# A change to a kernel

A Trainium2 kernel in raw Bass. Each change is traced through the code before it is run; then its result is given, and at the end why.

## The inputs

From the reference program:

~~~python
D_MODEL = 1024
BATCH = 1
SEQ = 128
DEPTH = 2
DEC_BATCH = 1
DEC_SEQ = 256
PAST_LEN = 128
GRID_W = 64
GDN_HEADS = 4
GDN_DK = 128
GDN_DV = 128
GDN_W = GDN_HEADS * GDN_DV
SHORT_CONV = 5
GDN_CHUNK = 64
GLA_HEADS = 4
GLA_DK = 64
GLA_DV = 128
GLA_KW = GLA_HEADS * GLA_DK
GLA_VW = GLA_HEADS * GLA_DV
GLA_RANK = 16
GLA_TAU = 16.0
GLA_CHUNK = 64
DIFF_HEADS = 4
DIFF_DH = 64
DIFF_VD = 2 * DIFF_DH
DIFF_QW = DIFF_HEADS * 2 * DIFF_DH
DIFF_VW = DIFF_HEADS * DIFF_VD
Q_BLOCK = 128
ROPE_THETA = 10000.0
MIX_W = 512
N_BRANCH = 3
N_EXPERTS = 16
N_GROUPS = 4
GROUP_SIZE = N_EXPERTS // N_GROUPS
TOP_K = 2
D_FF = 512
ALPHA = (2 * DEPTH) ** 0.25
BETA_INIT = (8 * DEPTH) ** -0.25
EPS = 1e-6
IN_SIZES = (3 * GDN_W, GDN_W, 2 * GDN_HEADS, 2 * GDN_HEADS,
            GLA_KW, GLA_KW, GLA_VW, GLA_VW, 2 * GLA_RANK,
            DIFF_QW, DIFF_QW, DIFF_VW, N_BRANCH * D_MODEL)
IN_SPLITS = tuple(sum(IN_SIZES[:i + 1]) for i in range(len(IN_SIZES) - 1))
D_IN = sum(IN_SIZES)
~~~

The reference program's inputs, by name, type and shape:

~~~text
x_prompt: float32 [1, 128, 1024]
x_sample: float32 [1, 256, 1024]
c: float32 [1, 1024]
state_gdn: float32 [1, 2, 2, 4, 128, 128]
state_gla: float32 [1, 2, 2, 4, 64, 128]
cache_k: float32 [1, 2, 128, 4, 128]
cache_v: float32 [1, 2, 128, 4, 128]
c_ctx: float32 [1024]
w_mod: float32 [2, 1024, 6144]
b_mod: float32 [2, 6144]
w_in: float32 [2, 1024, 8240]
gdn_conv: float32 [2, 5, 1536]
gdn_a_log: float32 [2, 2, 4]
gdn_dt_bias: float32 [2, 2, 4]
gdn_norm: float32 [2, 128]
gla_w_gate: float32 [2, 2, 16, 256]
gla_b_gate: float32 [2, 2, 256]
gla_norm: float32 [2, 128]
diff_lambda: float32 [2, 4, 64]
diff_norm: float32 [2, 128]
w_branch: float32 [2, 3, 512, 1024]
w_out: float32 [2, 1024, 1024]
ln_g: float32 [2, 2, 1024]
ln_b: float32 [2, 2, 1024]
router_w: float32 [1024, 16]
router_b: float32 [16]
exp_w_gate: float32 [2, 16, 1024, 512]
exp_w_up: float32 [2, 16, 1024, 512]
exp_w_down: float32 [2, 16, 512, 1024]
~~~

## The kernel

This version passes the check below. Parts that the changes do not touch are left out, as marked.

~~~python
from contextlib import ExitStack
import concourse.bass as bass
import numpy as np
from concourse import mybir
F32 = mybir.dt.float32
U32 = mybir.dt.uint32
ALU = mybir.AluOpType
ACT = mybir.ActivationFunctionType
AX = mybir.AxisListType
P = 128
D = 1024
KC = D // P
DEPTH = 2
SEQ, DEC = 128, 256
T = (SEQ + DEC) // P
TOK = T * P
H = 4
W5 = 512
# ... lines 19 to 21 left out
DH = 64
PAST = 128
KEYS = DEC + PAST
TAPS = 5
E = 16
NG = 4
ALPHA = (2 * DEPTH) ** 0.25
EPS = 1e-6
# ... lines 30 to 32 left out
CW = TOK + 2
# ... lines 34 to 36 left out
SLOTS = 64
MORE = TOK * 2 // SLOTS
JOBS = E + MORE + 2
PAIRS_MAX = (E + MORE) // 2
# ... lines 41 to 43 left out
def lam_init(l):
    return 0.8 - 0.6 * float(np.exp(-0.3 * l))
# ... lines 46 to 70 left out
    for half, where in enumerate((pos // 64, pos % 64)):
# ... lines 72 to 75 left out
    at, where = 0, {}
# ... lines 77 to 80 left out
def program(nc, a, consts, y_prompt, y_sample, new_gdn, new_gla, new_k, new_v):
    order, place, dense_end = [], {}, []
    _, cwhere = constants()
    with ExitStack() as ctx:
        def sb(name, width, parts=P):
            return ctx.enter_context(nc.sbuf_tensor(name, [parts, width], F32))
        sems = {}
        def sem(name):
            if name not in sems:
                sems[name] = ctx.enter_context(nc.semaphore(name))
            return sems[name]
# ... lines 92 to 103 left out
        wsmall = sb("wsmall", DEPTH * KC * 48)
        convrow = sb("convrow", DEPTH * P, 12 * TAPS)
        convc = sb("convc", 12 * TAPS)
# ... lines 107 to 113 stand in the diff
        otok = sb("otok", T * W5)
        shared = sb("shared", 13312)
# ... lines 116 to 118 left out
        lnp, mtmp = tail[:, 0:2 * D], tail[:, 2 * D:]
# ... lines 120 to 122 left out
        u_att = proj
# ... lines 124 to 127 left out
        def c(name, a0=None, a1=None):
            at, w = cwhere[name]
            return cst[:, at + (a0 or 0):at + (w if a1 is None else a1)]
        def fan(ap, n):
            return ap.unsqueeze(1).broadcast_to([ap.shape[0], n, ap.shape[-1]])
        def wide(ap, w):
            return ap.unsqueeze(2).broadcast_to([ap.shape[0], ap.shape[1], w])
        xv = x[:, :].rearrange("p (t d) -> p t d", t=T)
# ... lines 136 to 140 left out
        ot = qkvp[:, 0:12 * TOK].rearrange("p (m t) -> p m t", m=12)
# ... lines 142 to 149 left out
        dqv = late[:, 0:T * W5].rearrange("p (t w) -> p t w", t=T)
# ... lines 151 to 153 left out
        ov = otok[:, :].rearrange("p (t w) -> p t w", t=T)
# ... lines 155 to 158 left out
        htok = proj[:, 0:T * D].rearrange("p (t d) -> p t d", t=T)
        hot = qkvp[:, 0:384].rearrange("p (t u s) -> p t u s", t=T, u=2)
# ... lines 161 to 171 stand in the diff
        chunk_end = {}
        def take(pe, key):
            b = turn[0] % 7
            turn[0] += 1
            if filled[b]:
                pe.wait_ge(bank_free[b], filled[b])
            filled[b] += 1
            fills[key] = (b, filled[b], 0)
            return banks[b], bank_full[b]
        def full(eng, key, e=None):
            b, n, turn_ = fills[key]
            eng.wait_ge(bank_full[b], n if e is None else e * turn_ + n)
            return banks[b], bank_free[b]
        def drained(eng, key, e=None, back=0):
            b, n, turn_ = fills[key]
            eng.wait_ge(bank_free[b], n - back * turn_ if e is None else e * turn_ + (n - back * turn_))
        def arrived(eng, key, e=None):
# ... lines 189 to 218 left out
            return col(1030 + 8 * p, 8)
# ... lines 220 to 231 stand in the diff
            b = EXPERT_BANKS[name]
            eng.wait_ge(sem(f"expert_{name}_full"), n * len(b) + (k + 1))
            return banks[b[k]], sem(f"expert_{name}_free")
        def used(eng, name, n, k=0):
            ahead = len(EXPERT_BANKS["back"]) if name == "back" else 0
            eng.wait_ge(sem(f"expert_{name}_free"), n * len(EXPERT_BANKS[name]) + (k + 1 + ahead))
# ... lines 238 to 249 stand in the diff
            act.wait_ge(sem("conv_done"), l * 12 + m + 1)
# ... lines 251 to 256 left out
        def branch_root(act, l, br):
            act.wait_ge(sem("branch_var"), l * 3 + br + 1)
            act.activation(col(SS, 12), col(SS, 12), ACT.Sqrt).then_inc(sem("branch_std"), 1)
        def branch_ot(act, l, br):
            for h in range(H):
                ps, free = full(act, ("ot", l, br, h))
                act.activation(ot[:, br * 4 + h, :], ps[:, 0:TOK], ACT.Copy).then_inc(free, 1)
# ... lines 264 to 267 left out
        def _(pe):
# ... lines 269 to 310 left out
            def mod_columns(l, j):
                drained(pe, ("modrow", l, j))
                if j % 6 == 0 and l * 2 + j // 6:
                    pe.wait_ge(sem("mod_out"), l * 2 + j // 6)
                for b in range(4):
                    at = (l * 48 + j * 4 + b) * 2
                    mm = pe.matmul(mod_bank[:, at:at + 2], mrow[:, b * P:(b + 1) * P], c("mod_sum"), start=True, stop=True)
                if j % 6 == 5:
                    mm.then_inc(sem("mod_done"), 1)
            def gate_rows(l, which):
                pe.wait_ge(sem("mod_out"), l * 2 + which + 1)
# ... lines 322 to 332 left out
            for l in range(DEPTH):
# ... lines 334 to 554 left out
                mod_columns(l, 10)
                mod_rows(l, 11)
                slot = arrived(pe, ("dq", l, 0))
# ... lines 558 to 568 stand in the diff
                    ps, ready = take(pe, ("kt", l, t))
# ... lines 570 to 575 left out
                    for h in range(H):
# ... lines 577 to 614 stand in the diff
                                           start=(i == 0), stop=(i == len(tiles_k) - 1))
                        mm.then_inc(ready, 1)
                if l + 1 < DEPTH:
# ... lines 618 to 682 left out
                first_slot = dense_end[l] % RING
# ... lines 684 to 690 stand in the diff
                    return ring[:, slot * CHUNK_W:(slot + 1) * CHUNK_W].rearrange("p (u k n) -> p u k n", u=2, k=4)
# ... lines 692 to 742 left out
                hidden(before, "gate", 0)
                hidden(before, "up", 2)
                gather(before + 1)
# ... lines 746 to 751 stand in the diff
                    output(n)
# ... lines 753 to 778 left out
                pe.sem_inc(sem("experts_done"), 1)
        @block.sync
        def _(sp):
# ... lines 782 to 812 left out
            def pair_used(j, q):
                if j == 0:
                    sp.wait_ge(sem("expert_up_full"), q + 1)
                elif j in (1, 2):
                    sp.wait_ge(sem("expert_out_full"), q * 2 + j)
                elif j == 4:
                    sp.wait_ge(sem("expert_gate_full"), q + 1)
                else:
                    sp.wait_ge(sem("expert_chunk_used"), q * 2 + (1 if j == 3 else 2))
            def reusable(n):
                full(sp, chunk_end[order[n]])
            for l in range(DEPTH):
# ... lines 825 to 830 left out
                    load(order[n])
# ... lines 832 to 841 stand in the diff
                               for u in range(2)]
# ... lines 843 to 846 left out
            sp.wait_ge(sem("experts_done"), DEPTH)
        @block.gpsimd
        def _(pool):
            steps = [0]
            def link(ins):
                steps[0] += 1
                ins.then_inc(sem("pool_steps"), 1)
                pool.wait_ge(sem("pool_steps"), steps[0])
# ... lines 855 to 882 left out
            for l in range(DEPTH):
                if l:
                    pool.wait_ge(sem("experts_done"), l)
                for at in (0, 130, 388):
                    ins = pool.memset(qk[:, :, at:at + 2], 0.0)
# ... lines 888 to 971 left out
                pool.memset(u_att[:, 0:2 * W5], 0.0).then_inc(sem("dq_zeroed"), 1)
# ... lines 973 to 979 left out
            pool.wait_ge(sem("x_ready"), DEPTH * 2 * T)
            pool.dma_start(y_prompt[0], xv[:, 0, :]).then_inc(sem("outputs"), 16)
            pool.dma_start(y_sample[0].rearrange("(t p) d -> p t d", p=P), xv[:, 1:3, :]).then_inc(sem("outputs"), 16)
            pool.wait_ge(sem("outputs"), 16 * (2 * DEPTH + 2))
            pool.wait_ge(sem("kv_out"), 32 * DEPTH)
            pool.wait_ge(sem("gla_out"), 64 * DEPTH)
        @block.scalar
        def _(act):
            steps = [0]
            def link(ins):
                steps[0] += 1
                ins.then_inc(sem("act_steps"), 1)
                act.wait_ge(sem("act_steps"), steps[0])
# ... lines 993 to 998 stand in the diff
                elif l:
                    act.wait_ge(sem("x_ready"), l * 2 * T)
                for half in range(2):
                    for cond in range(2):
                        ps, free = full(act, ("modg", l, which, half, cond))
                        act.activation(gatev[:, cond, half * W5:(half + 1) * W5], ps[:, :], ACT.Copy).then_inc(free, 1)
# ... lines 1005 to 1008 left out
            def mod_rows_in(l, j):
                ps, free = full(act, ("modrow", l, j))
                act.activation(mrow[:, :], ps[:, :], ACT.Copy).then_inc(free, 1)
            for l in range(DEPTH):
# ... lines 1013 to 1075 left out
                for t in range(T):
                    ps, _ = full(act, ("glog", l, t))
# ... lines 1078 to 1085 left out
                for p in range(3):
# ... lines 1087 to 1101 left out
                    for hh in range(2):
                        ins = act.activation(gl_qz[hh * 64:hh * 64 + 64, hh * W5:(hh + 1) * W5], ps[hh * 64:hh * 64 + 64, :], ACT.Copy)
                    ins.then_inc(free, 1)
                    ps, free = full(act, ("k_in", l, p))
                    act.activation(gl_k, ps[:, :], ACT.Copy).then_inc(free, 1)
                    ps, free = full(act, ("q_dec", l, p))
                    act.activation(gl_dec, ps[:, :], ACT.Copy).then_inc(free, 1)
# ... lines 1109 to 1111 left out
                for name, v in (("dq", dqv), ("dk", dkv), ("dv", dvv)):
                    for t in range(T):
                        ps, free = full(act, (name, l, t))
                        act.activation(v[:, t, :], ps[:, :], ACT.Copy).then_inc(free, 1)
# ... lines 1116 to 1118 left out
                act.activation(col(LAM, 2), col(LAM, 2), ACT.Exp).then_inc(sem("lam_exp"), 1)
# ... lines 1120 to 1152 stand in the diff
                branch_ot(act, l, 2)
                for s in range(3):
                    for half in range(2):
# ... lines 1156 to 1162 left out
                        if s == half == 0 and l + 1 < DEPTH:
                            mod_rows_in(l + 1, 5)
                for k in range(KC):
# ... lines 1166 to 1179 stand in the diff
                        act.activation(xg[:, half * W5:(half + 1) * W5], ps[:, :], ACT.Copy).then_inc(free, 1)
# ... lines 1181 to 1183 left out
                def turned_in(q):
                    ps, free = made(act, "turned", q)
                    act.activation(ht, ps[:, :], ACT.Copy).then_inc(free, 1)
                def choice_in(q):
                    ps, free = made(act, "choice", q)
                    act.activation(hott, ps[:, 0:TOK], ACT.Copy).then_inc(free, 1)
                def output_in(q):
                    for half in range(2):
                        ps, free = made(act, "out", q, half)
                        act.activation(oe[:, half * W5:(half + 1) * W5], ps[:, :], ACT.Copy).then_inc(free, 1)
                tokens_in(before)
                gate_silu(before)
# ... lines 1196 to 1201 stand in the diff
                    gate_silu(n + 1)
                    tokens_in(n + 2)
# ... lines 1204 to 1210 stand in the diff
            def link(ins):
# ... lines 1212 to 1237 stand in the diff
                for k in range(KC):
                    ps, free = full(dve, ("xt", l, which, k))
                    dve.tensor_scalar(xtv[:, k, 0:SEQ], ps[:, 0:SEQ], modv[:, l, scale + k, 0:1], modv[:, l, shift + k, 0:1],
# ... lines 1241 to 1243 left out
            def finish(l, br):
# ... lines 1245 to 1248 left out
                dve.tensor_scalar(col(SS, 12), col(SS, 12), 1.0 / P, EPS, ALU.mult, ALU.add).then_inc(sem("branch_var"), 1)
# ... lines 1250 to 1259 left out
            def mod_out(l, which):
                dve.wait_ge(sem("mod_done"), l * 2 + which + 1)
                at = l * 48 + which * 24
                dve.tensor_tensor(modt[:, 2 * at:2 * at + 48].rearrange("p (i c) -> p i c", c=2),
                                  mod_bank[:, 2 * at:2 * at + 48].rearrange("p (i c) -> p i c", c=2),
                                  wide(bcol[:, at:at + 24], 2), ALU.add).then_inc(sem("mod_out"), 1)
# ... lines 1266 to 1272 left out
            for l in range(DEPTH):
# ... lines 1274 to 1279 left out
                for m in range(12):
# ... lines 1281 to 1285 left out
                    for k in range(1, TAPS):
                        ins = dve.scalar_tensor_tensor(out=tmp, in0=qk[:, m, k:k + CW], scalar=convc[:, 12 * k + m:12 * k + m + 1],
# ... lines 1288 to 1316 left out
                for p, tiles in enumerate(PAIRS):
                    for d, t in enumerate(tiles):
# ... lines 1319 to 1321 left out
                        for h in range(H):
                            ins = dve.tensor_scalar(gd(d, "dt", h), ps[:, h * P:(h + 1) * P], col(GC + at + h, 1), 0.0,
# ... lines 1324 to 1352 left out
                    for d, t in enumerate(tiles):
# ... lines 1354 to 1356 left out
                        ins = dve.tensor_tensor(h4(gd(d, "y")), h4(vtok[:, t, :]), wide(col(BETA + at, 4), P), ALU.mult)
# ... lines 1358 to 1410 left out
                for p, tiles in enumerate(PAIRS):
                    for name, src, key in (("q_in", 0, "gla_rel"), ("k_in", 256, "gla_rel"), ("q_dec", 0, "gla_sum"), ("k_tail", 256, "gla_tail")):
                        drained(dve, (key, l, p))
                        for d, t in enumerate(tiles):
                            w = gl(name)[:, d * 256:(d + 1) * 256]
                            ins = dve.tensor_tensor(w, w, gqkv[:, t, src:src + 256], ALU.mult)
# ... lines 1417 to 1432 left out
                    for step in range(2):
                        for d, t in enumerate(tiles):
# ... lines 1435 to 1437 left out
                            dve.tensor_tensor(ov[tok, t, :], ov[tok, t, :], ps[tok, :], ALU.add).then_inc(free, 1)
# ... lines 1439 to 1445 left out
                            for hp in range(2):
                                for hh in range(2):
                                    rr, cc = slice(hh * 64, hh * 64 + 64), slice(hp * 256 + hh * P, hp * 256 + hh * P + P)
                                    g0 = (d * 2 + hp) * 2 + ch
                                    ins = dve.scalar_tensor_tensor(out=s[rr, cc], in0=s[rr, cc], scalar=gla_gt(p)[rr, g0:g0 + 1],
                                                                   in1=ps[rr, cc], op0=ALU.mult, op1=ALU.add)
# ... lines 1452 to 1464 stand in the diff
                        drained(dve, (name, l, t))
# ... lines 1466 to 1470 left out
                        for j in range(2):
                            for r in range(2):
                                link(dve.tensor_tensor(tp5[:, :, r, j, :],
                                                       s5[:, :, r, 1 - j, :],
                                                       fan(sin[:, r, j, :], 8), ALU.mult))
                        s8 = s.rearrange("p (g w) -> p g w", g=8)
# ... lines 1477 to 1510 stand in the diff
                    for t in range(T):
                        for half in range(2):
# ... lines 1513 to 1518 left out
                            else:
                                dve.tensor_tensor(tmp, mg[:, t, cut], ps[:, :], ALU.mult).then_inc(free, 1)
                                drained(dve, ("branch", l, s, t, half))
                                ins = dve.tensor_tensor(mix[:, t, cut], mix[:, t, cut], tmp, ALU.add)
                                if s == 2 and t == T - 1 and half == 1:
                                    ins.then_inc(sem("mixed"), 1)
# ... lines 1525 to 1529 left out
                for half in range(2):
                    for t in range(T):
                        cut = slice(half * W5, (half + 1) * W5)
                        ps, free = full(dve, (("outl", half), l, t))
# ... lines 1534 to 1539 stand in the diff
                drained(dve, ("router", l))
                dve.wait_ge(sem("router_in"), 32)
                link(dve.tensor_tensor(col(bi, 48).rearrange("p (t e) -> p t e", t=T), col(sc, 48).rearrange("p (t e) -> p t e", t=T),
# ... lines 1543 to 1552 left out
                    link(dve.tensor_tensor(b3, b3, fan(c("before"), n), ALU.mult))
# ... lines 1554 to 1571 left out
                dve.tensor_scalar(chosen, col(sc, 48), 0.0, None, ALU.is_gt).then_inc(sem("chosen"), 1)
# ... lines 1573 to 1576 left out
                link(dve.tensor_scalar(places[:, :, 0:E], col(bi, 48).rearrange("p (t e) -> p t e", t=T), -1.0, None, ALU.add))
# ... lines 1578 to 1616 stand in the diff
                        e = bass.ds(experts[u], 1)
                        dve.tensor_copy(gsel[:, :, u:u + 1], gates[:, :, e])
                        ins = dve.tensor_tensor(hot[:, :, u, :], fan(c("slots")[:, bass.ds(firsts[u], SLOTS)], T),
                                                places[:, :, e].broadcast_to([P, T, SLOTS]), ALU.is_equal)
                    ins.then_inc(sem("hot"), 1)
                def weigh(q):
                    dve.wait_ge(sem("hot"), q + (l + 1))
                    for u in range(2):
                        ins = dve.tensor_tensor(hotg[:, :, u, :], hot[:, :, u, :], wide(gsel[:, :, u], SLOTS), ALU.mult)
                    ins.then_inc(sem("hot_gated"), 1)
# ... lines 1627 to 1630 left out
                def add(q):
                    for k in range(2 * T):
                        ycut = yacc[:, k // 2, k % 2 * W5:(k % 2 + 1) * W5]
                        added(dve, q, k)
                        ps, free = made(dve, "back", q, k)
# ... lines 1636 to 1641 stand in the diff
                multiply(before)
                with dve.Fori(0, turns) as i:
                    n = i + before
# ... lines 1645 to 1656 left out
                drained(dve, ("modg", l, 1, 1, 1))
# ... lines 1658 to 1663 stand in the diff
        "diff_norm", "w_branch", "w_out", "ln_g", "ln_b", "router_w", "router_b", "exp_w_gate", "exp_w_up", "exp_w_down"]
_OUTS = [("y_prompt", (1, SEQ, D)), ("y_sample", (1, DEC, D)), ("new_gdn", (1, DEPTH, 2, H, P, P)),
         ("new_gla", (1, DEPTH, 2, H, GLA_DK, P)), ("new_k", (1, DEPTH, SEQ, H, P)), ("new_v", (1, DEPTH, SEQ, H, P))]
# ... lines 1667 to 1679 left out
~~~

## The check

Each version is built for the chip and then run in the instruction-level simulator with its race detector on. The run must end, and the outputs must be finite and agree with the reference within bounds. A version can fail by a data race, a semaphore race, a deadlock, NaN or inf, wrong values, a read of memory that it has not written, or a refusal by the build. The simulator fills memory that was never written with NaN and refuses most reads of bytes that still belong to an earlier tile.

## Change 1, to the kernel above

~~~diff
--- before.py
+++ after.py
@@ -107,7 +107,7 @@
         par = sb("par", DEPTH * 656)
         wgate = sb("wgate", DEPTH * W5, 33)
         lrt = sb("lrt", TOK, 33)
-        small = sb("small", 1060 + 2 + 2 * T)
+        small = sb("small", 1060 + 2 + 3 * T)
         s_gdn = sb("s_gdn", DIR * W5)
         s_gla = sb("s_gla", 2 * DIR * W5)
         qkvp = sb("qkvp", 12 * 390)
@@ -161,11 +161,11 @@
         hotg = qkvp[:, 384:768].rearrange("p (t u s) -> p t u s", t=T, u=2)
         xg, ag, hact, ht = late[:, 0:1024], late[:, 1024:1536], late[:, 1536:2048], late[:, 2048:2560]
         oe, hott = late[:, 2560:3584], late[:, 3584:3968]
-        jobs = ctx.enter_context(nc.sbuf_tensor("jobs", [1, 3 * JOBS + 2], mybir.dt.int32))
+        jobs = ctx.enter_context(nc.sbuf_tensor("jobs", [1, 3 * JOBS + 1 + DEPTH], mybir.dt.int32))
         def col(at, n):
             return small[:, at:at + n]
         BETA, GG, GC, TOTC, EGC, ETOT, ETAIL, BEGC = (24 * n for n in range(8))
-        AB, EXPA, LAM, LPROD, SS, RS, NM, SUMP, RP, ST, MV, RTR, GSEL = 192, 216, 224, 228, 360, 376, 392, 396, 400, 404, 428, 440, 1062
+        AB, EXPA, LAM, LPROD, SS, RS, NM, SUMP, RP, ST, MV, RTR, GSEL, NMR = 192, 216, 224, 228, 360, 376, 392, 396, 400, 228, 428, 440, 1062, 1068
         filled = [0] * 8
         fills = {}
         turn = [0]
@@ -220,12 +220,13 @@
         dk_all = u_att[:, 1024:3072].rearrange("p (h k) -> p h k", h=H)
         def dq_z(s, h):
             return u_att[:, s * W5 + h * P:s * W5 + (h + 1) * P]
-        def dp(s):
-            return u_att[:, 3584 + s * KEYS:3584 + (s + 1) * KEYS]
+        def dp(n, s):
+            at = 3072 + (n % 2 * 2 + s) * KEYS
+            return u_att[:, at:at + KEYS]
         def dw(i):
-            return u_att[:, 4352 + i * KEYS:4352 + (i + 1) * KEYS]
+            return u_att[:, 4608 + i * KEYS:4608 + (i + 1) * KEYS]
         def dwt(i):
-            return u_att[:, 5120 + i * KEYS:5120 + (i + 1) * KEYS]
+            return u_att[:, 5376 + i * KEYS:5376 + (i + 1) * KEYS]
         EXPERT_BANKS = dict(out=(0, 1), gate=(2,), up=(3,), gather=(4, 5), turned=(6,), back=(7, 0, 1, 2, 3, 4),
                             choice=(5,))
         def made(eng, name, n, k=0):
@@ -238,12 +239,14 @@
         def added(eng, n, k):
             eng.wait_ge(sem("expert_back_free"), n * len(EXPERT_BANKS["back"]) + (k + 1))
         W_AT, X_AT, S_AT, TURNS_AT, BEFORE_AT = 0, JOBS, 2 * JOBS, 3 * JOBS, 3 * JOBS + 1
-        def listed(eng, l):
+        def before_layer(eng, l):
+            if l == 0:
+                return 0
+            eng.wait_ge(sem("jobs_listed"), l)
+            return eng.value_load(jobs[0:1, BEFORE_AT + l:BEFORE_AT + l + 1], min_val=E // 2, max_val=l * PAIRS_MAX)
+        def turns_of(eng, l):
             eng.wait_ge(sem("jobs_listed"), l + 1)
-            turns = eng.value_load(jobs[0:1, TURNS_AT:TURNS_AT + 1], min_val=E // 2 - 1, max_val=PAIRS_MAX - 1)
-            if l == 0:
-                return turns, 0
-            return turns, eng.value_load(jobs[0:1, BEFORE_AT:BEFORE_AT + 1], min_val=E // 2, max_val=PAIRS_MAX)
+            return eng.value_load(jobs[0:1, TURNS_AT:TURNS_AT + 1], min_val=E // 2 - 1, max_val=PAIRS_MAX - 1)
         def level_count(l, p, d, v):
             return ((l * 3 + p) * LEVELS + v) * DIR + d + 1
         def silu(act, l, m):
@@ -558,11 +561,11 @@
                 tokens_product("dq", l, lambda k: ring_in[slot][:, k, :])
                 chunk_end["dq", l, 0] = ("dq", l, T - 1)
                 finish_branch(l, 1)
+                mod_columns(l, 11)
                 for name in ("dk", "dv"):
                     slot = arrived(pe, (name, l, 0))
                     tokens_product(name, l, lambda k: ring_in[slot][:, k, :])
                     chunk_end[name, l, 0] = (name, l, T - 1)
-                mod_columns(l, 11)
                 if l + 1 < DEPTH:
                     mod_rows(l + 1, 0)
                 for t in range(T + 1):
@@ -577,38 +580,38 @@
                         src = ckv[:, h * P:(h + 1) * P] if t == T else dkv[:, t, h * P:(h + 1) * P]
                         mm = pe.transpose(ps[:, h * P:(h + 1) * P], src, c("ident"))
                     mm.then_inc(ready, 1)
-                for t in range(T):
-                    ps, ready = take(pe, ("qt", l, t))
-                    if t == 0:
-                        drained(pe, ("dq", l, 0))
-                    for h in range(H):
-                        mm = pe.transpose(ps[:, h * P:(h + 1) * P], dqv[:, t, h * P:(h + 1) * P], c("ident"))
-                    mm.then_inc(ready, 1)
-                    lo, hi = (0, P) if t == 0 else (P, P + KEYS)
-                    tiles_k = [0] if t == 0 else [1, 2, 3]
-                    for hh in range(H + 1):
-                        if hh < H:
-                            for s in range(2):
-                                ps, ready = take(pe, ("sc", l, t, hh, s))
-                                if hh == 0 and s == 0:
-                                    drained(pe, ("qt", l, t))
-                                    drained(pe, ("kt", l, T))
-                                pe.matmul(ps[:, 0:hi - lo], dq_z(s, hh), dk_all[:, hh, :][:, lo:hi],
-                                          start=True, stop=True).then_inc(ready, 1)
-                        if l + 1 < DEPTH and hh == 1:
+                for m in range(T * H + 1):
+                    if m < T * H:
+                        t, h = divmod(m, H)
+                        if h == 0:
+                            ps, ready = take(pe, ("qt", l, t))
+                            if t == 0:
+                                drained(pe, ("dq", l, 0))
+                            for hh in range(H):
+                                mm = pe.transpose(ps[:, hh * P:(hh + 1) * P], dqv[:, t, hh * P:(hh + 1) * P], c("ident"))
+                            mm.then_inc(ready, 1)
+                        lo, hi = (0, P) if t == 0 else (P, P + KEYS)
+                        for s in range(2):
+                            ps, ready = take(pe, ("sc", l, m, s))
+                            if h == 0 and s == 0:
+                                drained(pe, ("qt", l, t))
+                                drained(pe, ("kt", l, T))
+                            pe.matmul(ps[:, 0:hi - lo], dq_z(s, h), dk_all[:, h, :][:, lo:hi],
+                                      start=True, stop=True).then_inc(ready, 1)
+                        if l + 1 < DEPTH and h == 1:
                             mod_columns(l + 1, t)
                             mod_rows(l + 1, t + 1)
-                        if hh == 0:
-                            continue
-                        h = hh - 1
-                        n = (l * T + t) * H + h
-                        ps, ready = take(pe, ("wt", l, t, h))
+                    if m:
+                        t, h = divmod(m - 1, H)
+                        n = l * T * H + m - 1
+                        tiles_k = [0] if t == 0 else [1, 2, 3]
+                        ps, ready = take(pe, ("wt", n))
                         pe.wait_ge(sem("attn_weights"), n + 1)
                         for i in range(len(tiles_k)):
                             mm = pe.transpose(ps[:, i * P:(i + 1) * P], dw(n % 2)[:, i * P:(i + 1) * P], c("ident"))
                         mm.then_inc(ready, 1)
-                        ps, ready = take(pe, ("att", l, t, h))
-                        drained(pe, ("wt", l, t, h))
+                        ps, ready = take(pe, ("att", n))
+                        drained(pe, ("wt", n))
                         for i, kt in enumerate(tiles_k):
                             val = ckv[:, W5 + h * P:W5 + (h + 1) * P] if kt == 3 else dvv[:, kt, h * P:(h + 1) * P]
                             mm = pe.matmul(ps[:, 0:P], dwt(n % 2)[:, i * P:(i + 1) * P], val,
@@ -684,7 +687,7 @@
                 for b in range(7):
                     pe.wait_ge(bank_free[b], filled[b])
                 pe.wait_ge(sem("mod_out"), min(l * 2 + 3, DEPTH * 2))
-                turns, before = listed(pe, l)
+                before = before_layer(pe, l)
                 def chunk(q, j):
                     pe.wait_ge(sem(f"expert_chunk{j % RING}_in"), q * 64 + 32 * (j // RING + 1))
                     slot = (first_slot + j) % RING
@@ -746,6 +749,7 @@
                 turned(before)
                 used(pe, "gather", before + (l + 1), 1)
                 choice(before)
+                turns = turns_of(pe, l)
                 with pe.Fori(0, turns) as i:
                     n = i + before
                     added(pe, n, 2)
@@ -832,10 +836,11 @@
                 for j in range(RING):
                     reusable(dense_end[l] - RING + j)
                     load_pair(l, j, (0, 1))
-                turns, before = listed(sp, l)
+                before = before_layer(sp, l)
                 for j in range(RING, 6):
                     pair_used(j, before)
                     load_pair(l, j, (0, 1))
+                turns = turns_of(sp, l)
                 with sp.Fori(0, turns) as i:
                     n = i + before
                     experts = [sp.value_load(jobs[0:1, bass.ds(i * 2 + (W_AT + 2 + u), 1)], min_val=0, max_val=E - 1)
@@ -993,6 +998,13 @@
             def root(at, n, name, k):
                 act.wait_ge(sem(name + "_var"), k)
                 act.activation(col(at, n), col(at, n), ACT.Sqrt).then_inc(sem(name + "_std"), 1)
+            def centre(l, which):
+                n = l * 2 + which
+                root(RS, T, "ln", n + 1)
+                act.wait_ge(sem("ln_factors"), n + 1)
+                for t in range(T):
+                    act.activation(xv[:, t, :], xv[:, t, :], ACT.Identity, bias=col(NMR + t, 1), scale=col(RS + t, 1))\
+                        .then_inc(sem("ln_centred"), 1)
             def gates_out(l, which):
                 if which:
                     drained(act, (("outl", 1), l, T - 1))
@@ -1120,33 +1132,36 @@
                 for t in range(T + 1):
                     ps, free = full(act, ("kt", l, t))
                     act.activation(dk_all[:, :, t * P:(t + 1) * P], ps[:, :].rearrange("p (h i) -> p h i", h=H), ACT.Copy).then_inc(free, 1)
-                for t in range(T):
-                    ps, free = full(act, ("qt", l, t))
-                    if t == 0:
-                        act.wait_ge(sem("dq_zeroed"), l + 1)
-                    else:
-                        full(act, ("sc", l, t - 1, H - 1, 1))
-                    for s in range(2):
-                        ins = act.activation(u_att[s * 64:s * 64 + 64, s * W5:(s + 1) * W5], ps[s * 64:s * 64 + 64, :], ACT.Copy)
-                    ins.then_inc(free, 1)
-                    nk = P if t == 0 else KEYS
-                    for hh in range(H + 1):
-                        if hh < H:
-                            n = (l * T + t) * H + hh
+                for m in range(T * H + 1):
+                    if m < T * H:
+                        t, h = divmod(m, H)
+                        n = l * T * H + m
+                        if h == 0:
+                            ps, free = full(act, ("qt", l, t))
+                            if t == 0:
+                                act.wait_ge(sem("dq_zeroed"), l + 1)
+                            else:
+                                full(act, ("sc", l, m - 1, 1))
                             for s in range(2):
-                                ps, free = full(act, ("sc", l, t, hh, s))
-                                act.wait_ge(sem("neg_max"), 2 * n + s + 1)
-                                act.activation(dp(s)[:, 0:nk], ps[:, 0:nk], ACT.Exp, bias=col(NM + s, 1), scale=DH ** -0.5,
-                                               accum_out=col(SUMP + s, 1)).then_inc(free, 1)
-                        if l + 1 < DEPTH and hh == 1:
+                                ins = act.activation(u_att[s * 64:s * 64 + 64, s * W5:(s + 1) * W5], ps[s * 64:s * 64 + 64, :], ACT.Copy)
+                            ins.then_inc(free, 1)
+                        nk = P if t == 0 else KEYS
+                        if n > 1:
+                            act.wait_ge(sem("attn_weights"), n - 1)
+                        for s in range(2):
+                            ps, free = full(act, ("sc", l, m, s))
+                            act.wait_ge(sem("neg_max"), 2 * n + s + 1)
+                            act.activation(dp(n, s)[:, 0:nk], ps[:, 0:nk], ACT.Exp, bias=col(NM + n % 2 * 2 + s, 1), scale=DH ** -0.5,
+                                           accum_out=col(SUMP + n % 2 * 2 + s, 1)).then_inc(free, 1)
+                        if l + 1 < DEPTH and h == 1:
                             mod_rows_in(l + 1, t + 1)
-                        if hh:
-                            n = (l * T + t) * H + hh - 1
-                            ps, free = full(act, ("wt", l, t, hh - 1))
-                            if n > 1:
-                                m = n - 2
-                                full(act, ("att", m // (T * H), m // H % T, m % H))
-                            act.activation(dwt(n % 2)[:, 0:nk], ps[:, 0:nk], ACT.Copy).then_inc(free, 1)
+                    if m:
+                        n = l * T * H + m - 1
+                        nk = P if m <= H else KEYS
+                        ps, free = full(act, ("wt", n))
+                        if n > 1:
+                            full(act, ("att", n - 2))
+                        act.activation(dwt(n % 2)[:, 0:nk], ps[:, 0:nk], ACT.Copy).then_inc(free, 1)
                 if l + 1 < DEPTH:
                     mod_rows_in(l + 1, 4)
                 branch_root(act, l, 2)
@@ -1166,14 +1181,14 @@
                     ps, free = full(act, ("mixt", l, k))
                     act.activation(xtv[:, k, :], ps[:, 0:TOK], ACT.Copy).then_inc(free, 1)
                 gates_out(l, 1)
-                root(RS, T, "ln", l * 2 + 1)
+                centre(l, 0)
                 ps, free = full(act, ("router", l))
                 act.activation(col(RTR, 48), ps[:, 0:48], ACT.Sigmoid).then_inc(free, 1)
                 for t in range(T):
                     for half in range(2):
                         ps, free = full(act, ("htok", l, t, half))
                         act.activation(htok[:, t, half * W5:(half + 1) * W5], ps[:, :], ACT.Copy).then_inc(free, 1)
-                turns, before = listed(act, l)
+                before = before_layer(act, l)
                 def tokens_in(q):
                     for half in range(2):
                         ps, free = made(act, "gather", q + l, half)
@@ -1196,6 +1211,7 @@
                 tokens_in(before + 1)
                 turned_in(before)
                 choice_in(before)
+                turns = turns_of(act, l)
                 with act.Fori(0, turns) as i:
                     n = i + before
                     output_in(n)
@@ -1204,7 +1220,7 @@
                     turned_in(n + 1)
                     choice_in(n + 1)
                 output_in(turns + before)
-                root(RS, T, "ln", l * 2 + 2)
+                centre(l, 1)
         @block.vector
         def _(dve):
             steps = [0]
@@ -1212,26 +1228,31 @@
                 steps[0] += 1
                 ins.then_inc(sem("dve_steps"), 1)
                 dve.wait_ge(sem("dve_steps"), steps[0])
+            def statistics(t, half):
+                ins = dve.bn_stats(col(ST + t * 12 + half * 6, 6), xv[:, t, half * W5:(half + 1) * W5])
+                link(ins)
             def layer_norm(l, which):
                 n = l * 2 + which
                 for t in range(T):
-                    for half in range(2):
-                        ins = dve.bn_stats(col(ST + half * 6, 6), xv[:, t, half * W5:(half + 1) * W5])
-                        link(ins)
-                    link(dve.bn_aggr(col(MV + 2 * t, 2), col(ST, 12)))
-                    ins = dve.tensor_scalar(col(RS + t, 1), col(MV + 2 * t + 1, 1), EPS, None, ALU.add)
-                    if t < T - 1:
-                        link(ins)
-                ins.then_inc(sem("ln_var"), 1)
+                    link(dve.bn_aggr(col(MV + 2 * t, 2), col(ST + t * 12, 12)))
+                mv = col(MV, 2 * T).rearrange("p (t s) -> p t s", s=2)
+                dve.tensor_scalar(col(RS, T), mv[:, :, 1], EPS, None, ALU.add).then_inc(sem("ln_var"), 1)
                 dve.wait_ge(sem("ln_std"), n + 1)
                 link(dve.reciprocal(col(RS, T), col(RS, T)))
+                dve.scalar_tensor_tensor(out=col(NMR, T), in0=mv[:, :, 0], scalar=-1.0, in1=col(RS, T),
+                                         op0=ALU.mult, op1=ALU.mult).then_inc(sem("ln_factors"), 1)
                 dve.wait_ge(sem("ln_in"), 32 * (n + 1))
-                for t in range(T):
-                    link(dve.tensor_scalar(xv[:, t, :], xv[:, t, :], col(MV + 2 * t, 1), col(RS + t, 1), ALU.subtract, ALU.mult))
-                for t in range(T):
-                    link(dve.tensor_tensor(xv[:, t, :], xv[:, t, :], lnp[:, 0:D], ALU.mult))
-                for t in range(T):
+                def weight(t):
+                    dve.wait_ge(sem("ln_centred"), n * T + t + 1)
+                    dve.tensor_tensor(xv[:, t, :], xv[:, t, :], lnp[:, 0:D], ALU.mult).then_inc(sem("ln_weighted"), 1)
+                def bias(t):
+                    dve.wait_ge(sem("ln_weighted"), n * T + t + 1)
                     dve.tensor_tensor(xv[:, t, :], xv[:, t, :], lnp[:, D:2 * D], ALU.add).then_inc(sem("x_ready"), 1)
+                weight(0)
+                for t in range(1, T):
+                    weight(t)
+                    bias(t - 1)
+                bias(T - 1)
             def modulate(l, which):
                 shift, scale = (0, 8) if which == 0 else (24, 32)
                 dve.wait_ge(sem("mod_out"), l * 2 + which + 1)
@@ -1452,13 +1473,9 @@
                             ins.then_inc(free, 1)
                             drained(dve, ("gla_ds", l, p, d, step))
                 finish(l, 1)
-                mod_out(l, 1)
                 lp = par[:, l * 656 + 400:l * 656 + 656].rearrange("p (a s d) -> p a s d", a=2, s=2)
                 link(dve.tensor_tensor(col(LPROD, 128).rearrange("p (a d) -> p a d", a=2), lp[:, :, 0, :], lp[:, :, 1, :], ALU.mult))
                 dve.tensor_reduce(col(LAM, 2), col(LPROD, 128).rearrange("p (a d) -> p a d", a=2), AX.X, ALU.add).then_inc(sem("lam_parts"), 1)
-                dve.wait_ge(sem("lam_exp"), l + 1)
-                link(dve.tensor_tensor(col(LAM, 1), col(LAM, 1), col(LAM + 1, 1), ALU.subtract))
-                link(dve.tensor_scalar(col(LAM, 1), col(LAM, 1), lam_init(l), None, ALU.add))
                 tmp = u_att[:, 3072:3584]
                 for t in (1, 2):
                     for name, v in (("dq", dqv), ("dk", dkv)):
@@ -1477,34 +1494,42 @@
                         link(dve.tensor_tensor(s8, s8, fan(rope[:, 0:64], 8), ALU.mult))
                         dve.tensor_tensor(s, s, tmp, ALU.add).then_inc(sem("roped"), 1)
                         dve.wait_ge(sem("roped"), (l * 2 + t - 1) * 2 + (1 if name == "dq" else 2))
-                for t in range(T):
-                    nk = P if t == 0 else KEYS
-                    for hh in range(H + 1):
-                        if hh < H:
-                            n = (l * T + t) * H + hh
-                            for s in range(2):
-                                ps, _ = full(dve, ("sc", l, t, hh, s))
-                                link(dve.tensor_reduce(col(NM + s, 1), ps[:, 0:nk], AX.X, ALU.max))
-                                dve.tensor_scalar(col(NM + s, 1), col(NM + s, 1), -DH ** -0.5, None, ALU.mult).then_inc(sem("neg_max"), 1)
-                        if hh < H:
-                            drained(dve, ("sc", l, t, hh, 0))
-                            drained(dve, ("sc", l, t, hh, 1))
-                            link(dve.reciprocal(col(RP, 2), col(SUMP, 2)))
-                            link(dve.tensor_tensor(col(RP + 1, 1), col(RP + 1, 1), col(LAM, 1), ALU.mult))
-                            link(dve.tensor_scalar(dp(1)[:, 0:nk], dp(1)[:, 0:nk], col(RP + 1, 1), None, ALU.mult))
-                            if n > 1:
-                                m = n - 2
-                                full(dve, ("wt", m // (T * H), m // H % T, m % H))
-                            dve.scalar_tensor_tensor(out=dw(n % 2)[:, 0:nk], in0=dp(0)[:, 0:nk], scalar=col(RP, 1), in1=dp(1)[:, 0:nk],
-                                                     op0=ALU.mult, op1=ALU.subtract).then_inc(sem("attn_weights"), 1)
-                            dve.wait_ge(sem("attn_weights"), n + 1)
-                        if hh:
-                            h = hh - 1
-                            ps, free = full(dve, ("att", l, t, h))
-                            if t == 0 and h == 0:
-                                drained(dve, ("ot", l, 1, H - 1))
-                            dve.tensor_copy(ov[:, t, h * P:(h + 1) * P], ps[:, 0:P]).then_inc(free, 1)
-                drained(dve, ("att", l, T - 1, H - 1))
+                mod_out(l, 1)
+                dve.wait_ge(sem("lam_exp"), l + 1)
+                link(dve.tensor_tensor(col(LAM, 1), col(LAM, 1), col(LAM + 1, 1), ALU.subtract))
+                link(dve.tensor_scalar(col(LAM, 1), col(LAM, 1), lam_init(l), None, ALU.add))
+                for m in range(T * H + 2):
+                    if m < T * H:
+                        n = l * T * H + m
+                        nk = P if m < H else KEYS
+                        for s in range(2):
+                            top = col(NM + n % 2 * 2 + s, 1)
+                            ps, _ = full(dve, ("sc", l, m, s))
+                            link(dve.tensor_reduce(top, ps[:, 0:nk], AX.X, ALU.max))
+                            dve.tensor_scalar(top, top, -DH ** -0.5, None, ALU.mult).then_inc(sem("neg_max"), 1)
+                    if 0 < m <= T * H:
+                        n = l * T * H + m - 1
+                        nk = P if m <= H else KEYS
+                        drained(dve, ("sc", l, m - 1, 0))
+                        drained(dve, ("sc", l, m - 1, 1))
+                        rp = RP + n % 2 * 2
+                        if n > 1:
+                            dve.wait_ge(sem("attn_weights"), n - 1)
+                        link(dve.reciprocal(col(rp, 2), col(SUMP + n % 2 * 2, 2)))
+                        link(dve.tensor_tensor(col(rp + 1, 1), col(rp + 1, 1), col(LAM, 1), ALU.mult))
+                        link(dve.tensor_scalar(dp(n, 1)[:, 0:nk], dp(n, 1)[:, 0:nk], col(rp + 1, 1), None, ALU.mult))
+                        if n > 1:
+                            full(dve, ("wt", n - 2))
+                        dve.scalar_tensor_tensor(out=dw(n % 2)[:, 0:nk], in0=dp(n, 0)[:, 0:nk], scalar=col(rp, 1), in1=dp(n, 1)[:, 0:nk],
+                                                 op0=ALU.mult, op1=ALU.subtract).then_inc(sem("attn_weights"), 1)
+                    if m > 1:
+                        t, h = divmod(m - 2, H)
+                        n = l * T * H + m - 2
+                        ps, free = full(dve, ("att", n))
+                        if m == 2:
+                            drained(dve, ("ot", l, 1, H - 1))
+                        dve.tensor_copy(ov[:, t, h * P:(h + 1) * P], ps[:, 0:P]).then_inc(free, 1)
+                drained(dve, ("att", (l + 1) * T * H - 1))
                 finish(l, 2)
                 tmp = mtmp
                 for s in range(3):
@@ -1534,6 +1559,7 @@
                         dve.tensor_tensor(tmp, gatev[:, min(t, 1), cut], ps[:, :], ALU.mult).then_inc(free, 1)
                         drained(dve, (("outl", half), l, t))
                         link(dve.scalar_tensor_tensor(out=xv[:, t, cut], in0=xv[:, t, cut], scalar=ALPHA, in1=tmp, op0=ALU.mult, op1=ALU.add))
+                        statistics(t, half)
                 layer_norm(l, 0)
                 modulate(l, 1)
                 sc, bi, cm, eq, rk, gs, gr = (RTR + at for at in (0, 48, 96, 288, 480, 528, 540))
@@ -1578,39 +1604,7 @@
                 num, mor, inc = (small[0:1, RTR + at:RTR + at + E] for at in (0, 16, 32))
                 dve.tensor_copy(num, ps[0:1, 48:64]).then_inc(free, 1)
                 drained(dve, ("places", l))
-                link(dve.tensor_scalar(mor, num, float(SLOTS), None, ALU.is_gt))
-                for s in range(2, TOK // SLOTS):
-                    link(dve.scalar_tensor_tensor(out=mor, in0=num, scalar=float(SLOTS * s), in1=mor, op0=ALU.is_gt, op1=ALU.add))
-                link(dve.tensor_tensor_scan(inc, c("ones")[0:1, 0:E], mor, 0.0, ALU.mult, ALU.add))
-                nj = JOBS - E
-                ja = otok[0:1, 2 * W5:2 * W5 + nj * E].rearrange("p (j e) -> p j e", j=nj)
-                je, jc = (otok[0:1, 2 * W5 + at:2 * W5 + at + nj] for at in (nj * E, nj * (E + 1)))
-                idx = c("slots")[0:1, 0:nj]
-                link(dve.tensor_tensor(ja, fan(inc, nj), wide(idx, E), ALU.is_le))
-                link(dve.tensor_reduce(je, ja, AX.X, ALU.add))
-                link(dve.tensor_tensor(ja, ja, fan(mor, nj), ALU.mult))
-                link(dve.tensor_reduce(jc, ja, AX.X, ALU.add))
-                link(dve.tensor_tensor(jc, idx, jc, ALU.subtract))
-                link(dve.tensor_scalar(jc, jc, 1.0, float(SLOTS), ALU.add, ALU.mult))
-                link(dve.tensor_scalar(jc, jc, float(TOK - SLOTS), 0.0, ALU.min, ALU.max))
-                pairs, total = otok[0:1, 2 * W5 + nj * (E + 2):2 * W5 + nj * (E + 3)], small[0:1, 1060:1061]
-                link(dve.tensor_scalar(pairs, idx, 2.0, None, ALU.mult))
-                link(dve.tensor_tensor(pairs, pairs, inc[:, E - 1:E].broadcast_to([1, nj]), ALU.is_lt))
-                link(dve.tensor_reduce(num[:, 0:1], pairs, AX.X, ALU.add))
-                if l:
-                    dve.wait_ge(sem("experts_done"), l)
-                    link(dve.tensor_copy(jobs[0:1, BEFORE_AT:BEFORE_AT + 1], total))
-                for at in (W_AT, X_AT):
-                    link(dve.tensor_copy(jobs[0:1, at:at + E], c("slots")[0:1, 0:E]))
-                link(dve.tensor_scalar(jobs[0:1, S_AT:S_AT + E], c("slots")[0:1, 0:E], 0.0, None, ALU.mult))
-                link(dve.tensor_copy(jobs[0:1, X_AT + E:X_AT + JOBS], je))
-                link(dve.tensor_scalar(je, je, float(E - 1), None, ALU.min))
-                link(dve.tensor_copy(jobs[0:1, W_AT + E:W_AT + JOBS], je))
-                link(dve.tensor_copy(jobs[0:1, S_AT + E:S_AT + JOBS], jc))
-                link(dve.tensor_scalar(total, num[:, 0:1], float(E // 2), None, ALU.add))
-                dve.tensor_scalar(jobs[0:1, TURNS_AT:TURNS_AT + 1], num[:, 0:1], float(E // 2 - 1), None, ALU.add)\
-                    .then_inc(sem("jobs_listed"), 1)
-                turns, before = listed(dve, l)
+                before = before_layer(dve, l)
                 gsel = col(GSEL, 2 * T).rearrange("p (t u) -> p t u", t=T)
                 def pick(q, experts, firsts):
                     for u in range(2):
@@ -1636,6 +1630,44 @@
                         dve.tensor_tensor(ycut, ycut, ps[:, :], ALU.add).then_inc(free, 1)
                 pick(before, (0, 1), (0, 0))
                 weigh(before)
+                link(dve.tensor_scalar(mor, num, float(SLOTS), None, ALU.is_gt))
+                for s in range(2, TOK // SLOTS):
+                    link(dve.scalar_tensor_tensor(out=mor, in0=num, scalar=float(SLOTS * s), in1=mor, op0=ALU.is_gt, op1=ALU.add))
+                link(dve.tensor_tensor_scan(inc, c("ones")[0:1, 0:E], mor, 0.0, ALU.mult, ALU.add))
+                nj = JOBS - E
+                ja = otok[0:1, 2 * W5:2 * W5 + nj * E].rearrange("p (j e) -> p j e", j=nj)
+                je, jc = (otok[0:1, 2 * W5 + at:2 * W5 + at + nj] for at in (nj * E, nj * (E + 1)))
+                idx = c("slots")[0:1, 0:nj]
+                link(dve.tensor_tensor(ja, fan(inc, nj), wide(idx, E), ALU.is_le))
+                link(dve.tensor_reduce(je, ja, AX.X, ALU.add))
+                link(dve.tensor_tensor(ja, ja, fan(mor, nj), ALU.mult))
+                link(dve.tensor_reduce(jc, ja, AX.X, ALU.add))
+                link(dve.tensor_tensor(jc, idx, jc, ALU.subtract))
+                link(dve.tensor_scalar(jc, jc, 1.0, float(SLOTS), ALU.add, ALU.mult))
+                link(dve.tensor_scalar(jc, jc, float(TOK - SLOTS), 0.0, ALU.min, ALU.max))
+                pairs, total = otok[0:1, 2 * W5 + nj * (E + 2):2 * W5 + nj * (E + 3)], small[0:1, 1060:1061]
+                link(dve.tensor_scalar(pairs, idx, 2.0, None, ALU.mult))
+                link(dve.tensor_tensor(pairs, pairs, inc[:, E - 1:E].broadcast_to([1, nj]), ALU.is_lt))
+                link(dve.tensor_reduce(num[:, 0:1], pairs, AX.X, ALU.add))
+                if l:
+                    dve.wait_ge(sem("experts_done"), l)
+                for at in (W_AT, X_AT):
+                    link(dve.tensor_copy(jobs[0:1, at:at + E], c("slots")[0:1, 0:E]))
+                link(dve.tensor_scalar(jobs[0:1, S_AT:S_AT + E], c("slots")[0:1, 0:E], 0.0, None, ALU.mult))
+                link(dve.tensor_copy(jobs[0:1, X_AT + E:X_AT + JOBS], je))
+                link(dve.tensor_scalar(je, je, float(E - 1), None, ALU.min))
+                link(dve.tensor_copy(jobs[0:1, W_AT + E:W_AT + JOBS], je))
+                link(dve.tensor_copy(jobs[0:1, S_AT + E:S_AT + JOBS], jc))
+                if l == 0:
+                    link(dve.tensor_scalar(total, num[:, 0:1], float(E // 2), None, ALU.add))
+                else:
+                    link(dve.tensor_tensor(total, total, num[:, 0:1], ALU.add))
+                    link(dve.tensor_scalar(total, total, float(E // 2), None, ALU.add))
+                if l + 1 < DEPTH:
+                    link(dve.tensor_copy(jobs[0:1, BEFORE_AT + l + 1:BEFORE_AT + l + 2], total))
+                dve.tensor_scalar(jobs[0:1, TURNS_AT:TURNS_AT + 1], num[:, 0:1], float(E // 2 - 1), None, ALU.add)\
+                    .then_inc(sem("jobs_listed"), 1)
+                turns = turns_of(dve, l)
                 made(dve, "gather", before + l, 1)
                 dve.wait_ge(sem("hot_gated"), before + 1)
                 pick(before + 1, (2, 3), (0, 0))
@@ -1658,6 +1690,8 @@
                 for t in range(T):
                     link(dve.tensor_tensor(yacc[:, t, :], yacc[:, t, :], gatev[:, min(t, 1), :], ALU.mult))
                     link(dve.scalar_tensor_tensor(out=xv[:, t, :], in0=xv[:, t, :], scalar=ALPHA, in1=yacc[:, t, :], op0=ALU.mult, op1=ALU.add))
+                    for half in range(2):
+                        statistics(t, half)
                 layer_norm(l, 1)
 _INS = ["x_prompt", "x_sample", "c", "state_gdn", "state_gla", "cache_k", "cache_v", "c_ctx", "w_mod", "b_mod", "w_in",
         "gdn_conv", "gdn_a_log", "gdn_dt_bias", "gdn_norm", "gla_w_gate", "gla_b_gate", "gla_norm", "diff_lambda",
~~~

### Trace

1. The diff in order.
 - `small` grows to 1060+2+9 = 1071 columns.
 - `jobs` becomes 3*JOBS+1+DEPTH. `ST` moves to 228 and `NMR` is new at 1068.
 - `dp`, `dw`, `dwt` get new places in `u_att`; `dp` gains parity.
 - `listed` splits into `before_layer` and `turns_of`.
 - PE: `mod_columns(l, 11)` moves before dk/dv; attention becomes one loop over 12 heads; `turns_of` comes later. SP: `turns_of` comes later.
 - ACT: new `centre`, attention re-keyed, `turns_of` later.
 - DVE: `layer_norm` split with ACT, `statistics` moved into the producers, `mod_out(l, 1)` and lambda moved after rope, attention one head deeper, job list after the first `pick`/`weigh`.

2. Columns of `small`. GSEL is 1062..1067 and NMR 1068..1070, the last column. ST needs 36 columns, 228..263, inside LPROD (228..355). Does LPROD still live then? DVE alone writes LPROD; its reduce increments `lam_parts`, and DVE waits `lam_exp` before the heads, long before `statistics`. The next LPROD write follows linked `bn_aggr` reads. NM 392..395, SUMP 396..399 and RP 400..403 each hold two parities of two, ending where old ST began. Closed.

3. Places in `u_att`. dk_all ends at 3072. dp covers 3072 + 4*384 = 4608, dw runs to 5376, dwt to 6144; the old end was 5888. Is proj 6144 wide? Its defining line is left out. `shared` is 13312; three 1536-wide q, k, v views give 4608, and lnp with a 512 mtmp gives 2560, leaving 6144. That is consistent, not proof. dp(0,0) overlays rope's `tmp` (3072..3583): ACT writes it only after `neg_max`, and DVE raises that after waiting `roped` for its last read of `tmp`. Closed by those waits.

4. Head pipeline hazards, n = 0, 1, 2, 11.
 - ACT's exp of n writes dp and SUMP of parity n%2 after `attn_weights` >= n-1, so n=2 waits 1: weights 0 have finished reading. n=11 waits 10: weights 9 are finished.
 - DVE writes NM for n=2 at m=2; at m=1 it passed `drained(("sc", l, 0, ...))`, so exp 0 has read NM.
 - RP is protected by `wait_ge(sem("attn_weights"), n - 1)`, dw by `full(dve, ("wt", n - 2))`, dwt by `full(act, ("att", n - 2))`.
 - Score banks: DVE's max is linked and `neg_max` follows, then ACT reads; the engines never share the bank at once.
 - At l=1, m=0, n=12, `attn_weights` >= 11 is met by layer 0's 12.
 The removed same-iteration wait on `attn_weights` guarded buffers that now alternate, and the waits above replace it.

5. Can the seven rotating banks deadlock? PE order around m=4: sc30 sc31 wt2 att2, qt sc40 sc41 wt3 att3, sc50 sc51 modrow wt4 att4, sc60 sc61. A take waits for the one seven earlier: sc50 on wt2, sc51 on att2, modrow on qt, wt4 on sc40, sc61 on att3. DVE frees att2 at its m=4, needing sc4 (issued) and exp 3. ACT's exp 3 needs `neg_max` of head 3 and `attn_weights` >= 2; both come from DVE by m=3. att3 is freed at DVE m=5, needing sc5 and exp 4, both before sc61. The qt copy at m=4 waits sc(3,1), issued. At the end PE stops at m=12 with att(11); DVE reaches m=13 and copies it, then waits its own release. No cycle.

6. `mod_columns(l, 11)` now stands before dk. It begins with `drained(pe, ("modrow", l, 11))`, so ACT must reach `mod_rows_in(l, 11)` before its dk copies, or both stop. That ACT line is left out, in 1109..1111 or 1116..1118. PE's matching `mod_rows(l, 11)` precedes dq, and nothing printed puts the ACT copy after dk; this stays a residual risk. DVE's later `mod_out(l, 1)` waits `mod_done`, which needs nothing from attention. PE at m=1 waits `mod_out` >= 2 for layer 1's columns, which DVE gives before its head loop. mod_bank keeps write, read, write order.

7. `layer_norm`. DVE writes RS from mv[:, :, 1], raising `ln_var`. ACT takes the root and raises `ln_std`; DVE inverts it (linked), writes NMR = -mean*rstd and raises `ln_factors`. ACT then computes x*RS + NMR: the Trainium skill's ScalarE page gives func(scale*in + bias) with per-partition pointers, so the value is right. DVE's earlier xv reads were linked before `ln_var`. With n=0 `ln_centred` waits are 1, 2, 3; with n=3 they are 10, 11, 12. `bias(t)` waits `ln_weighted` n*3+t+1: weight 0, weight 1, bias 0, weight 2, bias 1, bias 2. `x_ready` still gains three per norm. The next norm overwrites RS and NMR after DVE passed all `ln_centred` waits. `lnp` keeps its `ln_in` wait. Each `statistics` follows a linked write of its half; `bn_aggr` takes 12 columns per t after both halves. Closed.

8. `centre(l, 0)` after `gates_out(l, 1)`: DVE reaches `ln_var` once the outl products are consumed, needing no later ACT line. `centre(l, 1)` follows the last `output_in`, in the old root's place. No circular wait.

9. Job list. For l=0 `before` is 0. For l=1 the wait is `jobs_listed` >= 1, and jobs[BEFORE_AT+1] = 3*JOBS+2 is the last element of 3*JOBS+3, written linked in layer 0 before the increment. total = num+8 is within 8..14; `turns` = num+7. At l=1 TURNS_AT is overwritten after `experts_done` >= 1, so layer 0's readers have finished. `total` at 1060 lies outside gla_gt (ending at 1053) and GSEL.

10. Does running experts before the list expose anything? First `pick` uses constants (0, 1) and reads gates and places; num, mor and inc formerly overwrote their columns before `pick`, so those tables cannot lie there. `ja` uses otok row 0 from column 1024; the printed expert buffers are in qkvp, late and proj. PE's first gather depends on `hot`, DVE work later than the router chain. DVE's list waits on nothing from PE in this layer, so PE, ACT and SP at `turns_of` are released. SP's early load_pair waits depend on PE's pre-loop products only. Closed.

11. Weighing: every traced reuse has a wait. The riskiest new access is ACT's in-place write of xv, closed by `ln_var` before and `ln_centred` after. What remains is the unseen place of ACT's `mod_rows_in(l, 11)` and the width of proj. The forecast is that the version passes.

Verdict before the run: it passes the check (chance of passing: 85 in 100).

### Result

The version passed the check.

## Why change 1 passed

A near version failed with a data race:

~~~text
RaceCondition: Single-core race (core 0)
WRITE(small) without proper synchronization with prior op READ(small) which is DVE instruction #499, but this WRITE is only synchronized with DVE instructions through #498.
[cut]
~~~

From that version to this one:

~~~diff
--- before.py
+++ after.py
@@ -1513,10 +1513,13 @@
                         drained(dve, ("sc", l, m - 1, 0))
                         drained(dve, ("sc", l, m - 1, 1))
-                        link(dve.reciprocal(col(RP, 2), col(SUMP + n % 2 * 2, 2)))
-                        link(dve.tensor_tensor(col(RP + 1, 1), col(RP + 1, 1), col(LAM, 1), ALU.mult))
-                        link(dve.tensor_scalar(dp(n, 1)[:, 0:nk], dp(n, 1)[:, 0:nk], col(RP + 1, 1), None, ALU.mult))
+                        rp = RP + n % 2 * 2
+                        if n > 1:
+                            dve.wait_ge(sem("attn_weights"), n - 1)
+                        link(dve.reciprocal(col(rp, 2), col(SUMP + n % 2 * 2, 2)))
+                        link(dve.tensor_tensor(col(rp + 1, 1), col(rp + 1, 1), col(LAM, 1), ALU.mult))
+                        link(dve.tensor_scalar(dp(n, 1)[:, 0:nk], dp(n, 1)[:, 0:nk], col(rp + 1, 1), None, ALU.mult))
                         if n > 1:
                             full(dve, ("wt", n - 2))
-                        dve.scalar_tensor_tensor(out=dw(n % 2)[:, 0:nk], in0=dp(n, 0)[:, 0:nk], scalar=col(RP, 1), in1=dp(n, 1)[:, 0:nk],
+                        dve.scalar_tensor_tensor(out=dw(n % 2)[:, 0:nk], in0=dp(n, 0)[:, 0:nk], scalar=col(rp, 1), in1=dp(n, 1)[:, 0:nk],
                                                  op0=ALU.mult, op1=ALU.subtract).then_inc(sem("attn_weights"), 1)
                     if m > 1:
~~~

One place where this change can break is the reciprocal scratch in `small`. Each head's `scalar_tensor_tensor` reads `col(rp, 1)`, and its own increment is on `attn_weights`; it is not passed to `link`. The old loop followed it with `dve.wait_ge(sem("attn_weights"), n + 1)`, so the next `reciprocal` could not overtake it. The change drops that wait to pipeline the heads.

Two lines replace it: `rp = RP + n % 2 * 2` and `dve.wait_ge(sem("attn_weights"), n - 1)`. Columns 400..401 serve even heads and 402..403 odd ones. The last reader of one parity is head n-2, whose increment brings the count to n-1. At n = 2 the wait is 1, at n = 11 it is 10, and at n = 12 (layer 1) it is 11.

The near version had one `RP` pair and no such wait. Its message, a WRITE(small) unsynchronized with the READ by DVE instruction #499, ordered only through #498, fits that: #498 is likely the linked `tensor_scalar` and #499 the unlinked `scalar_tensor_tensor`. The write is likely a later head's `reciprocal`; the message does not name it. The rule comes from the message: a DVE write must be synchronized with an earlier DVE read of the same bytes, and queue order alone did not satisfy it.

The trace in hindsight. The forecast was right. Step 4 decided it: it names the `RP` wait, and the counts it gives for ACT's wait of the same form (1 at n = 2, 11 at n = 12) recount correctly and hold for the `RP` wait too. It did not say that the read of `col(rp, 1)` is unlinked, which is what the near version's race turns on. Step 11 instead called ACT's write of `xv` the riskiest access.



Step 3 inferred the width of `proj` from left-out lines, step 6 left an ACT position open, and step 10 relied on unprinted table places, gather lines and `RING`. The pass settles for the simulator that none of these failed; it settles nothing about the chip.

To carry over. When a same-engine wait is removed to pipeline a loop, list every small scratch operand read by the instruction that wait covered, and check that before each is written again a wait or an explicit drain covers its last read, even where writer and reader share the engine.
